# A change to a kernel

A Trainium2 kernel in Tile. Each change is traced through the code before it is run; then its result is given, and at the end why.

## The inputs

From the reference program:

~~~python
D_MODEL = 1024
BATCH = 1
SEQ = 256
DEPTH = 1
MEM_LEN = 256
CHUNK = 64
ML_HEADS = 4
ML_DV = D_MODEL // ML_HEADS
ML_DQK = ML_DV // 2
ML_QK_W = ML_HEADS * ML_DQK
ML_V_W = ML_HEADS * ML_DV
GDN_DK = 128
GDN_DV = 128
GDN_QK_HEADS = D_MODEL // GDN_DK
GDN_V_HEADS = 2 * GDN_QK_HEADS
GDN_QK_W = GDN_QK_HEADS * GDN_DK
GDN_V_W = GDN_V_HEADS * GDN_DV
GDN_CONV_CH = 2 * GDN_QK_W + GDN_V_W
CONV_K = 4
XA_HEADS = 4
XA_DH = D_MODEL // XA_HEADS
N_EXPERTS = 32
TOP_K = 4
D_EXPERT = D_MODEL
SWIGLU_LIMIT = 7.0
SWIGLU_ALPHA = 1.702
MOE_BLOCK = 256
DN_ALPHA = (2 * DEPTH) ** 0.25
DN_BETA = (8 * DEPTH) ** -0.25
LN_EPS = 1e-5
RMS_EPS = 1e-6
IN_SPLITS = (ML_QK_W, ML_QK_W, ML_V_W, ML_V_W, 2 * ML_HEADS,
             GDN_CONV_CH, GDN_V_W, GDN_V_HEADS, GDN_V_HEADS, D_MODEL, D_MODEL)
IN_W = sum(IN_SPLITS)
kernel_name = 'hybrid_mlstm_gdn_xattn_moe_deepnorm'
~~~

The reference program's inputs, by name, type and shape:

~~~text
x: float32 [1, 256, 1024]
mem: float32 [1, 256, 1024]
ln_in_g: float32 [1024]
ln_in_b: float32 [1024]
w_in: float32 [1, 1024, 11304]
ml_gate_bias: float32 [1, 8]
ml_norm_g: float32 [1, 1024]
gdn_conv_w: float32 [1, 4, 4096]
gdn_a_log: float32 [1, 16]
gdn_dt_bias: float32 [1, 16]
gdn_norm_g: float32 [1, 128]
w_branch_ml: float32 [1, 1024, 1024]
w_branch_gdn: float32 [1, 2048, 1024]
w_mix_out: float32 [1, 1024, 1024]
ln1_g: float32 [1, 1024]
ln1_b: float32 [1, 1024]
xa_wq: float32 [1, 1024, 1024]
xa_wk: float32 [1, 1024, 1024]
xa_wv: float32 [1, 1024, 1024]
xa_wo: float32 [1, 1024, 1024]
ln2_g: float32 [1, 1024]
ln2_b: float32 [1, 1024]
w_router: float32 [1, 1024, 32]
b_router: float32 [1, 32]
w_gu: float32 [1, 32, 1024, 2048]
b_gu: float32 [1, 32, 2048]
w_dn: float32 [1, 32, 1024, 1024]
b_dn: float32 [1, 32, 1024]
ln3_g: float32 [1, 1024]
ln3_b: float32 [1, 1024]
~~~

## The kernel

This version passes the check below. Parts that the changes do not touch are left out, as marked.

~~~python
from contextlib import ExitStack
import concourse.bass as bass
import concourse.tile as tile
from concourse import mybir
from concourse._compat import with_exitstack
F32 = mybir.dt.float32
F32R = mybir.dt.float32r
BF16 = mybir.dt.bfloat16
I32 = mybir.dt.int32
U32 = mybir.dt.uint32
AF = mybir.ActivationFunctionType
OP = mybir.AluOpType
AX = mybir.AxisListType
PSUM = bass.MemoryType.PSUM
DRAM = bass.MemoryType.DRAM
S = 256
D = 1024
KT = 8
CH = 64
NCH = S // CH
HQ = 8
HV = 16
MH = 4
NE = 32
CAP = 64
ALPHA = 2.0 ** 0.25
NEG = -1.0e30
RING1, RING2, RING3 = 6, 8, 6
RING = RING1 + RING2 + RING3
GM_AT = []
IY = 6
LN1Y = 1
GM_PRE = 3
MQ0, MK0, MV0, MO0, MIF0 = 0, 512, 1024, 2048, 3072
CV0, GZ0, GA0, GM0, GG0 = 3080, 7176, 9224, 9256, 10280
class Block:
    def __init__(self, w2d, r0, c0, x, tm=False, first=True, last=True, evac=None, before=None, after=None):
        self.w2d, self.r0, self.c0, self.x, self.tm = w2d, r0, c0, x, tm
        self.first, self.last, self.evac, self.before, self.after = first, last, evac, before, after
        self.ps, self.half_evac = None, None
@with_exitstack
def tile_layer(ctx: ExitStack, tc: tile.TileContext, A, out, stop=None):
# ... lines 43 to 47 left out
    const = ctx.enter_context(tc.tile_pool(name="const", bufs=1))
    keep = ctx.enter_context(tc.tile_pool(name="keep", bufs=1))
    dram = ctx.enter_context(tc.tile_pool(name="dram", bufs=1, space=DRAM))
    pctx = ctx.enter_context(ExitStack())
    psum = pctx.enter_context(tc.tile_pool(name="psum", bufs=1, space=PSUM))
    sm = ctx.enter_context(tc.tile_pool(name="small", bufs=2))
    rctx = ctx.enter_context(ExitStack())
    wpool = rctx.enter_context(tc.tile_pool(name="wpool", bufs=1, side="right"))
    actx = ctx.enter_context(ExitStack())
    act1 = actx.enter_context(tc.tile_pool(name="act1", bufs=6, side="right"))
    tmp = actx.enter_context(tc.tile_pool(name="tmp", bufs=9, side="right"))
    lctx = ctx.enter_context(ExitStack())
    act2 = lctx.enter_context(tc.tile_pool(name="act2", bufs=9))
    mk_pool = lctx.enter_context(tc.tile_pool(name="mix_small", bufs=1))
    def ps_proj(name):
        return psum.tile([128, 512], F32, name=name, tag="pp", bufs=3)
    def ps_misc(name):
        return psum.tile([128, 512], F32, name=name, tag="pt", bufs=5)
    def a1(shape, dt, name):
        return act1.tile(shape, dt, name=name, tag="a1")
    def a2(shape, dt, name):
        return act2.tile(shape, dt, name=name, tag="a2")
    def t2(shape, name, dt=F32):
        return tmp.tile(shape, dt, name=name, tag="t2")
    def bcast_row(dst, ap1d):
        nc.gpsimd.dma_start(dst, bass.AP(tensor=ap1d.tensor, offset=ap1d.offset, ap=[[0, 128], [1, D]]))
    def dump(t):
        nc.sync.dma_start(out[0].rearrange("(t p) d -> p t d", p=128), t)
    blocks = []
    sides = []
    def load(b):
        b.raw = wpool.tile([128, KT, 256], F32, name="w_raw", tag="w_raw", bufs=2)
        for kh in range(2):
            r0 = b.r0 + kh * 512
            nc.sync.dma_start(b.raw[:, 4 * kh:4 * kh + 4],
                              b.w2d[r0:r0 + 512, b.c0:b.c0 + 256].rearrange("(k p) c -> p k c", p=128))
        b.hi, b.lo = [], []
    def split_part(b, c):
        if b.tm:
            shape, raw = [128, 4, 256], b.raw[:, 4 * c:4 * c + 4]
        else:
            shape, raw = [128, KT, 128], b.raw[:, :, c * 128:(c + 1) * 128]
        sp = wpool.tile([128, 2] + shape[1:], F32R, name="w_sp", tag="w_sp", bufs=4)
        hi, lo = sp[:, 0], sp[:, 1]
        nc.scalar.copy(hi, raw)
        nc.vector.tensor_sub(lo, raw, hi)
        b.hi.append(hi)
        b.lo.append(lo)
    def half(b, c):
        xh, xl = b.x
        if b.ps is None:
            if b.last:
                b.ps = ps_proj("ps_proj").rearrange("p (c t) -> p c t", c=2)
            else:
                b.ps = [ps_proj("ps_proj0")[:, :256], ps_proj("ps_proj1")[:, :256]]
        cs = slice(c * 128, (c + 1) * 128)
        o = b.ps[c] if isinstance(b.ps, list) else b.ps[:, c]
        for k in range(KT):
            st, sp = b.first and k == 0, b.last and k == KT - 1
            if b.tm:
                wh, wl = b.hi[k // 4][:, k % 4], b.lo[k // 4][:, k % 4]
                nc.tensor.matmul(o, xh[:, k, cs], wh, start=st, stop=False, skip_group_check=True)
                nc.tensor.matmul(o, xh[:, k, cs], wl, start=False, stop=False, skip_group_check=True)
                nc.tensor.matmul(o, xl[:, k, cs], wh, start=False, stop=sp, skip_group_check=True)
            else:
                wh, wl = b.hi[c][:, k], b.lo[c][:, k]
                nc.tensor.matmul(o, wh, xh[:, k], start=st, stop=False, skip_group_check=True)
                nc.tensor.matmul(o, wh, xl[:, k], start=False, stop=False, skip_group_check=True)
                nc.tensor.matmul(o, wl, xh[:, k], start=False, stop=sp, skip_group_check=True)
    def step_sides():
        for g in list(sides):
            try:
                next(g)
            except StopIteration:
                sides.remove(g)
    def drain(g):
        if g in sides:
            for _ in g:
                pass
            sides.remove(g)
    def spawn(g):
        sides.append(g)
        try:
            next(g)
        except StopIteration:
            sides.remove(g)
        return g
    def run_blocks(seq, ahead=()):
        full = list(seq) + list(ahead)
        def get(i):
            return full[i] if i < len(full) else None
        prev = None
        for i, b in enumerate(seq):
            for c in range(2):
                if c == 0:
                    for j in (i, i + 1, i + 2):
                        nb = get(j)
                        if nb is not None and not hasattr(nb, "raw"):
                            load(nb)
                    while len(b.hi) < 2:
                        split_part(b, len(b.hi))
                nb = get(i + 1)
                if nb is not None and len(nb.hi) == c:
                    split_part(nb, c)
                if c == 0 and b.before:
                    b.before()
                if not b.first and c == 0:
                    b.ps = full[i - 1].ps if i else prev_ps
                half(b, c)
                if b.half_evac:
                    spawn(b.half_evac(b.ps[:, c], c))
                step_sides()
                if c == 0 and prev is not None and prev.last and prev.evac:
                    spawn(prev.evac(prev.ps))
                    prev = None
            prev = b
        if prev is not None and prev.evac:
            spawn(prev.evac(prev.ps))
    def evac_now(gen):
        for _ in gen:
            pass
    ident = const.tile([128, 128], F32, name="ident")
    imj = const.tile([128, 128], F32, name="imj")
    nc.gpsimd.iota(imj, pattern=[[1, 128]], base=0, channel_multiplier=-1, allow_small_or_imprecise_dtypes=True)
    nc.vector.tensor_scalar(ident, imj, 0.0, None, op0=OP.is_equal)
    ones = const.tile([128, 128], F32, name="ones")
    nc.vector.memset(ones, 1.0)
    eps_ln = const.tile([128, 1], F32, name="eps_ln")
    nc.vector.memset(eps_ln, 1e-5)
    eps_rms = const.tile([128, 1], F32, name="eps_rms")
    nc.vector.memset(eps_rms, 1e-6)
    mt = a1([128, 2, D], F32, "mem_t")
    for t in range(2):
        nc.sync.dma_start(mt[:, t], mem2[t * 128:(t + 1) * 128])
    hres = keep.tile([128, 2, D], F32, name="hres")
    gb_in = a2([128, 2, D], F32, "ln_in_gb")
    bcast_row(gb_in[:, 0], A["ln_in_g"])
    bcast_row(gb_in[:, 1], A["ln_in_b"])
    def ln_norm(gb, mv, split_t=False):
        sd = sm.tile([128, 2], F32, name="ln_sd")
        nc.scalar.activation(sd, mv[:, :, 1], AF.Sqrt, bias=eps_ln)
        rs = sm.tile([128, 2], F32, name="ln_rs")
        nc.vector.reciprocal(rs, sd)
        for t in range(2):
            nc.vector.scalar_tensor_tensor(hres[:, t], hres[:, t], mv[:, t, 0:1], gb[:, 0], op0=OP.subtract, op1=OP.mult)
            nc.vector.scalar_tensor_tensor(hres[:, t], hres[:, t], rs[:, t:t + 1], gb[:, 1], op0=OP.mult, op1=OP.add)
            yield
    def transpose_split(src, hi, lo):
        for kp in range(KT // 2):
            ps = ps_misc("ps_tr").rearrange("p (k t) -> p k t", k=2)
            for k in range(2):
                for t in range(2):
                    nc.tensor.transpose(ps[:, k, t * 128:(t + 1) * 128],
                                        src[:, t, (2 * kp + k) * 128:(2 * kp + k + 1) * 128], ident)
            nc.scalar.copy(hi[:, 2 * kp:2 * kp + 2], ps)
            nc.vector.tensor_sub(lo[:, 2 * kp:2 * kp + 2], ps, hi[:, 2 * kp:2 * kp + 2])
            yield
    def small_params():
        P = {}
        P["smif"] = mk_pool.tile([128, KT, 8], F32, name="smif")
        P["sgab"] = mk_pool.tile([128, KT, 32], F32, name="sgab")
        nc.gpsimd.dma_start(P["smif"], w_in[:, MIF0:MIF0 + 8].rearrange("(k p) c -> p k c", p=128))
        nc.gpsimd.dma_start(P["sgab"], w_in[:, GA0:GA0 + 32].rearrange("(k p) c -> p k c", p=128))
        rb = P["rb"] = mk_pool.tile([128, 2], F32, name="rb")
        nc.gpsimd.memset(rb, 0.0)
        def col(dst, ap, off, n, step):
            nc.gpsimd.dma_start(dst, bass.AP(tensor=ap.tensor, offset=ap.offset + off, ap=[[step, n], [1, 1]]))
# ... lines 215 to 225 left out
    P = small_params()
# ... lines 227 to 230 left out
    mask128 = mk_pool.tile([128, 128], F32, name="mask128")
    nc.vector.tensor_scalar(mask128, imj, 0.0, NEG, op0=OP.is_lt, op1=OP.mult)
    mask_t = mk_pool.tile([128, CH], F32, name="mask_t")
    mask_n = mk_pool.tile([128, CH], F32, name="mask_n")
    for par in range(2):
        q = slice(par * 64, par * 64 + 64)
        nc.vector.tensor_scalar(mask_t[q], imj[q, par * 64:par * 64 + 64], 0.0, NEG, op0=OP.is_lt, op1=OP.mult)
        nc.vector.tensor_scalar(mask_n[q], imj[q, par * 64:par * 64 + 64], 0.0, NEG, op0=OP.is_ge, op1=OP.mult)
    sel_m = mk_pool.tile([MH, MH, 128], F32, name="sel_m")
    nc.vector.tensor_copy(sel_m, ident[:MH, :MH][:, :, None].to_broadcast([MH, MH, 128]))
    sel_p = a2([16, HQ, 2, 64], F32, "sel_p")
    r16 = mk_pool.tile([16, 2, HQ], F32, name="r16")
    nc.vector.tensor_copy(r16, ident[:16, :16].rearrange("r (p h) -> r p h", p=2))
    nc.vector.tensor_copy(sel_p, r16.rearrange("r p h -> r h p")[:, :, :, None].to_broadcast([16, HQ, 2, 64]))
    rst = mk_pool.tile([96, 2, 3, HQ], F32, name="rst")
# ... lines 246 to 248 left out
    sgn = mk_pool.tile([128, 1], F32, name="sgn")
# ... lines 250 to 254 left out
    for par in range(2):
        nc.gpsimd.tensor_copy(wsm[:, :, 96 + 8 * par:104 + 8 * par], gab[:, :, 0, par])
        nc.gpsimd.tensor_copy(wsm[:, :, 32 + 8 * par:40 + 8 * par], gab[:, :, 1, par])
    hT_hi = a1([128, KT, S], F32R, "hT_hi")
    hT_lo = a1([128, KT, S], F32R, "hT_lo")
    memT_hi = a1([128, KT, S], F32R, "memT_hi")
    memT_lo = a1([128, KT, S], F32R, "memT_lo")
    kT_sp = a1([128, KT, S], F32, "kT_sp")
    kT_d = dram.tile([128, KT * S], F32, name="kT_d")
    C = {}
    def gen_ln_in():
        st = sm.tile([128, 2, 2, 6], F32, name="ln_st0")
        mv = sm.tile([128, 2, 2], F32, name="ln_mv0")
        for t in range(2):
            for i in range(2):
                nc.vector.bn_stats(st[:, t, i], hres[:, t, i * 512:(i + 1) * 512])
            nc.vector.bn_aggr(mv[:, t], st[:, t])
        yield
        yield from ln_norm(gb_in, mv)
        yield from transpose_split(hres, hT_hi, hT_lo)
    def ev_xk(u):
        def f(ps):
            nc.scalar.copy(kT_sp[:, 2 * u:2 * u + 2], ps)
            if u == 3:
                nc.gpsimd.dma_start(kT_d, kT_sp.rearrange("p k t -> p (k t)"))
            return
            yield
        return f
    def gen_rows():
        fac = mk_pool.tile([128, 1], F32, name="fac")
# ... lines 285 to 292 left out
        cw = C["cw"] = mk_pool.tile([128, 4, 32], F32, name="cw")
        nc.vector.tensor_copy(cw, pv[:, 0:128].rearrange("p (j t) -> p j t", j=4))
        ng = C["ng"] = mk_pool.tile([128, 9], F32, name="ng")
        nc.vector.tensor_copy(ng, pv[:, 128:137])
        yield
        ps = ps_misc("ps_small")
# ... lines 299 to 302 left out
        stack = C["stack"] = mk_pool.tile([96, S], F32, name="stack")
        nc.vector.memset(stack, 0.0)
        L = slice(64, 112)
        R = a2([128, 8, S], F32, "row_tmp")
# ... lines 307 to 318 left out
        nc.scalar.activation(sp_l[L], sp_w[L], AF.Ln)
        nc.vector.scalar_tensor_tensor(sp_u[L], sp_w[L], 1.0, sp_u[L], op0=OP.subtract, op1=OP.subtract)
        nc.vector.reciprocal(sp_w[L], sp_w[L])
        yield
        nc.vector.tensor_mul(sp_u[L], sp_u[L], sp_w[L])
# ... lines 324 to 338 left out
        mc = C["mc"] = mk_pool.tile([MH, S], F32, name="mc")
# ... lines 340 to 347 left out
        gcol = C["gcol"] = mk_pool.tile([128, NCH, 3, HQ], F32, name="gcol")
        nc.vector.tensor_copy(gcol, pg)
        edec = C["edec"] = mk_pool.tile([128, NCH, HQ], F32, name="edec")
        nc.vector.tensor_sub(edec, gcol[:, :, 2], gcol[:, :, 0])
        nc.scalar.activation(edec, edec, AF.Exp)
        egam = C["egam"] = mk_pool.tile([128, NCH, HQ], F32, name="egam")
# ... lines 354 to 364 left out
        egt = C["egt"] = mk_pool.tile([128, NCH, HV], F32, name="egt")
        nc.scalar.activation(egt, pe1, AF.Exp)
        mflo = C["mflo"] = mk_pool.tile([128, 2, MH], F32, name="mflo")
        nc.scalar.activation(mflo, pc[:, :, 1], AF.Exp, scale=-1.0)
        mcol = C["mcol"] = mk_pool.tile([128, 2, MH], F32, name="mcol")
        nc.vector.tensor_copy(mcol, pc[:, :, 0])
    def gen_decay():
# ... lines 372 to 376 left out
        for hp in range(4):
            pd = ps_misc("ps_dec").rearrange("p (h c i) -> p h c i", h=2, c=NCH)
            for k in range(2):
                nc.tensor.matmul(pd[:, k], sel_p[:, 2 * hp + k].rearrange("r a j -> r (a j)"), gam,
                                 start=True, stop=True)
            hs = slice(2 * hp, 2 * hp + 2)
            gc = gcol[:, :, 0, hs].rearrange("p c h -> p h c")
            nc.vector.tensor_tensor(e_t[:, hs], pd, gc[:, :, :, None].to_broadcast([128, 2, NCH, CH]), op=OP.subtract)
            ms = slice(8 * hp, 8 * hp + 8)
            nc.vector.scalar_tensor_tensor(en2[:, ms], et2[:, ms], -1.0, mask_n[:, None, :].to_broadcast([128, 8, CH]),
                                           op0=OP.mult, op1=OP.add)
            nc.vector.tensor_tensor(et2[:, ms], et2[:, ms], mask_t[:, None, :].to_broadcast([128, 8, CH]), op=OP.add)
            yield
        for hp in range(2):
            ms = slice(16 * hp, 16 * hp + 16)
            nc.scalar.activation(en2[:, ms], en2[:, ms], AF.Exp)
            nc.scalar.activation(et2[:, ms], et2[:, ms], AF.Exp)
    kq, vP, kdt = [], [], []
    ssk = mk_pool.tile([128, HQ, NCH], F32, name="ssk")
    ssq = mk_pool.tile([128, HQ, NCH], F32, name="ssq")
    b2 = mk_pool.tile([128, NCH, HQ], F32, name="b2")
    begam = mk_pool.tile([128, NCH, HQ], F32, name="begam")
    rbeta = mk_pool.tile([128, NCH, HQ], F32, name="rbeta")
    def conv_taps(ps, ch0):
        cw = C["cw"]
        y = t2([128, 2, S], "cv_y")
        for c in range(2):
            nc.scalar.activation(y[:, c], ps[:, c], AF.Copy, scale=cw[:, 3, ch0 + c:ch0 + c + 1])
        for j in range(1, 4):
            for c in range(2):
                nc.vector.scalar_tensor_tensor(y[:, c, j:], ps[:, c, :S - j], cw[:, 3 - j, ch0 + c:ch0 + c + 1],
                                               y[:, c, j:], op0=OP.mult, op1=OP.add)
        return y
    def ev_k(u, is_q):
        def f(ps):
            if not kq:
                for i in range(2):
                    kq.append(a2([128, 4, NCH, 2, CH], F32, f"kq{i}"))
                    kdt.append(a2([128, 4, NCH, 128], F32, f"kdt{i}"))
            y = conv_taps(ps, 2 * u + (0 if is_q else 8))
            yield
            kd = a1([128, 2, 8, 128], F32, "kdup")
            dup = kd[:, 0].rearrange("p (h c) (a i) -> p h c a i", h=2, a=2)
            nc.scalar.activation(dup.rearrange("p h c a i -> p (h c) a i"),
                                 y.rearrange("p h (c i) -> p (h c) i", i=CH)[:, :, None, :].to_broadcast([128, 8, 2, CH]),
                                 AF.Silu)
            g, h0 = u // 2, 2 * (u % 2)
            nc.gpsimd.tensor_copy(kq[g][:, h0:h0 + 2, :, int(is_q)].rearrange("p h c i -> p (h c) i"),
                                  dup[:, :, :, 0].rearrange("p h c i -> p (h c) i"))
            sq = kd[:, 1]
            nc.scalar.activation(sq, dup.rearrange("p h c a i -> p (h c) (a i)"), AF.Square)
            yield
            yield
            p = ps_misc("ps_sq")
            for m in range(8):
                nc.tensor.matmul(p[:, m:m + 1], sq[:, m], ones[:, 0:1], start=True, stop=True)
            nc.vector.tensor_copy((ssq if is_q else ssk)[:, 2 * u:2 * u + 2], p[:, 0:8].rearrange("p (h c) -> p h c", h=2))
            if is_q:
                return
            for hh in range(2):
                pk = ps_misc("ps_kt").rearrange("p (c d) -> p c d", c=NCH)
                for c in range(NCH):
                    nc.tensor.transpose(pk[:, c], dup[:, hh, c].rearrange("p a i -> p (a i)"), ident)
                for c in range(NCH):
                    nc.scalar.activation(kdt[g][:, h0 + hh, c], pk[:, c], AF.Copy,
                                         scale=C["edec"][:, c, 2 * u + hh:2 * u + hh + 1])
                yield
        return f
    def gen_kk():
        e_t, e_n, gcol = C["e_t"], C["e_n"], C["gcol"]
        t = sm.tile([128, NCH, HQ], F32, name="b2_t")
# ... lines 448 to 465 left out
    def gen_inv():
        a_n = C["e_n"]
        an2 = a_n.rearrange("p h c j -> p (h c) j")
        a_d = dram.tile([4, 32, 32, 32], F32, name="a_d")
# ... lines 470 to 479 left out
        for _ in range(4):
# ... lines 481 to 492 left out
        xt_d = dram.tile([4, 32, 32, 32], F32, name="xt_d")
        x_d = dram.tile([2, 32, 32, 32], F32, name="x_d")
# ... lines 495 to 504 left out
        for _ in range(IY):
# ... lines 506 to 525 left out
    def ev_v(u):
        def f(ps):
            if not vP:
                for i in range(2):
                    vP.append(a2([128, 4, NCH, 128], F32, f"vP{i}"))
            y = conv_taps(ps, 16 + 2 * u)
            yield
            vt = t2([128, NCH, 2, CH], "v_t")
            nc.scalar.activation(vt.rearrange("p c a i -> p a c i"), y.rearrange("p a (c i) -> p a c i", i=CH), AF.Silu)
            yield
            yield
            pv = ps_misc("ps_vt").rearrange("p (c d) -> p c d", c=NCH)
            for c in range(NCH):
                nc.tensor.transpose(pv[:, c], vt[:, c].rearrange("p a i -> p (a i)"), ident)
            for c in range(NCH):
                nc.scalar.activation(vP[u // 4][:, u % 4, c], pv[:, c], AF.Copy, scale=rbeta[:, c, u:u + 1])
            C["v_done"] = C.get("v_done", 0) + 1
        return f
    oss = mk_pool.tile([128, NCH, HQ], F32, name="oss")
    def gen_scan():
        x_t = C["x_t"].rearrange("p (h c) i -> p h c i", h=HQ)
        attn = C["e_t"]
        egam, egt = C["egam"], C["egt"]
        st = a2([128, HQ, 2, 128], F32, "state")
        for c in range(NCH):
            V = {}
            def key_state(g):
                gs = slice(4 * g, 4 * g + 4)
                p = ps_misc("ps_ks").rearrange("p (h d) -> p h d", h=4)
                for k in range(4):
                    for par in range(2):
                        nc.tensor.matmul(p[par * 64:par * 64 + 64, k], kq[g][:, k, c, 0], st[:, 4 * g + k, par],
                                         start=True, stop=True)
                t1 = t2([128, 4, 128], "sc_t")
                nc.vector.tensor_mul(t1, p, begam[:, c, gs][:, :, None].to_broadcast([128, 4, 128]))
                nc.vector.tensor_sub(vP[g][:, :, c], vP[g][:, :, c], t1)
            def solve(g):
                gs = slice(4 * g, 4 * g + 4)
                p = ps_misc("ps_vn").rearrange("p (h d) -> p h d", h=4)
                for k in range(4):
                    for par in range(2):
                        q = slice(par * 64, par * 64 + 64)
                        nc.tensor.matmul(p[q, k], x_t[q, 4 * g + k, c], vP[g][q, k, c], start=True, stop=True)
                V[g] = t2([128, 4, 128], "vn")
                nc.scalar.copy(V[g], p)
                if c:
                    p = ps_misc("ps_qs").rearrange("p (h d) -> p h d", h=4)
                    for k in range(4):
                        for par in range(2):
                            nc.tensor.matmul(p[par * 64:par * 64 + 64, k], kq[g][:, k, c, 1], st[:, 4 * g + k, par],
                                             start=True, stop=True)
                    nc.vector.tensor_mul(vP[g][:, :, c], p, egam[:, c, gs][:, :, None].to_broadcast([128, 4, 128]))
            def update(g):
                gs = slice(4 * g, 4 * g + 4)
                if c + 1 < NCH:
                    if c:
                        nc.vector.tensor_mul(st[:, gs], st[:, gs],
                                             egt[:, c, 8 * g:8 * g + 8].rearrange("p (h a) -> p h a", a=2)[:, :, :, None]
                                             .to_broadcast([128, 4, 2, 128]))
                    for par in range(2):
                        q = slice(par * 64, par * 64 + 64)
                        p = ps_misc("ps_ds").rearrange("p (h d) -> p h d", h=4)
                        for k in range(4):
                            nc.tensor.matmul(p[:, k], kdt[g][q, k, c], V[g][q, k], start=True, stop=True)
                        if c:
                            nc.vector.tensor_add(st[:, gs, par], st[:, gs, par], p)
                        else:
                            nc.vector.tensor_copy(st[:, gs, par], p)
            def output(g):
                gs = slice(4 * g, 4 * g + 4)
                o = vP[g][:, :, c]
                p = ps_misc("ps_o").rearrange("p (h d) -> p h d", h=4)
                for k in range(4):
                    for par in range(2):
                        q = slice(par * 64, par * 64 + 64)
                        nc.tensor.matmul(p[q, k], attn[q, 4 * g + k, c], V[g][q, k], start=True, stop=True)
                if c:
                    nc.vector.tensor_add(o, o, p)
                else:
                    nc.vector.tensor_copy(o, p)
                osq = t2([128, 4, 128], "o_sq")
# ... lines 607 to 621 left out
        t = sm.tile([128, NCH, HQ], F32, name="os_t")
        nc.vector.tensor_scalar(t, ssq.rearrange("p h c -> p c h"), 128e-6, 128e-12, op0=OP.mult, op1=OP.add)
        nc.vector.scalar_tensor_tensor(t, oss, 1.0 / 128.0, t, op0=OP.mult, op1=OP.add)
        nc.scalar.activation(t, t, AF.Sqrt)
        nc.vector.reciprocal(t, t)
        oT = C["oT"] = [a2([128, KT, S], F32, f"oT{g}") for g in range(2)]
        for g in range(2):
# ... lines 629 to 637 left out
    M = {}
    def ev_mqk(u):
        def f(ps):
            if "qk" not in M:
                M["qk"] = a1([128, 2, MH, S], F32, "mqk")
            nc.scalar.activation(M["qk"][:, u // 2, 2 * (u % 2):2 * (u % 2) + 2], ps, AF.Copy,
                                 scale=1.0 if u < 2 else 128.0 ** -0.5)
            return
            yield
        return f
    def ev_mv(u):
        def f(ps):
            if "v" not in M:
                M["v"] = a1([128, 2, MH, 256], F32, "mvt")
            nc.scalar.copy(M["v"][:, :, u], ps)
            return
            yield
        return f
    def gen_mlstm():
        mqk, mvt, mc, mcol, mflo = M["qk"], M["v"], C["mc"], C["mcol"], C["mflo"]
        hm = M["h"] = a1([128, 2, D], F32, "hm")
        v4 = mk_pool.tile([128, 3, MH, 2], F32, name="ml_v")
        E = {}
# ... lines 661 to 674 left out
        def values(hd):
# ... lines 676 to 678 left out
            for t in range(2):
                pj = [e[:, 0:128]] if t == 0 else [e[:, 128:256], e[:, 256:384]]
                for jt, p in enumerate(pj):
                    nc.tensor.matmul(pn[:, t], p, mvt[:, jt, hd], start=jt == 0, stop=jt == t)
# ... lines 683 to 686 left out
            nc.vector.tensor_max(d, d, mflo[:, :, hd])
            nc.vector.reciprocal(d, d)
            for t in range(2):
                nc.scalar.activation(hm[:, t, hd * 256:(hd + 1) * 256], pn[:, t], AF.Copy, scale=v4[:, 0, hd, t:t + 1])
# ... lines 691 to 700 left out
        yield
        nc.scalar.activation(v4[:, 2], v4[:, 1], AF.Sqrt, bias=eps_rms, scale=1.0 / 256.0)
        nc.vector.reciprocal(v4[:, 2], v4[:, 2])
        for hd in range(MH):
            for t in range(2):
                hh = hm[:, t, hd * 256:(hd + 1) * 256]
                nc.vector.tensor_scalar(hh, hh, v4[:, 2, hd, t:t + 1], None, op0=OP.mult)
    def ev_gm(u):
        def f(ps):
            if "gm" not in M:
                M["gm"] = a1([128, KT, S], F32, "gm")
            nc.scalar.activation(M["gm"][:, 2 * u:2 * u + 2], ps, AF.Sigmoid)
            return
            yield
        return f
    def ev_mo(u):
        def f(ps):
            drain(M["gen"])
            if "hT" not in M:
                M["hT"] = (a1([128, KT, S], F32R, "hmT_hi"), a1([128, KT, S], F32R, "hmT_lo"))
            hi, lo = M["hT"]
            hm, ng = M["h"], C["ng"]
            sg = t2([128, 2, S], "gate_s")
            nc.scalar.activation(sg, ps, AF.Sigmoid)
            yield
            p = ps_misc("ps_hmT").rearrange("p (k t) -> p k t", k=2)
            for k in range(2):
                for t in range(2):
                    nc.tensor.transpose(p[:, k, t * 128:(t + 1) * 128],
                                        hm[:, t, (2 * u + k) * 128:(2 * u + k + 1) * 128], ident)
            for k in range(2):
                nc.vector.scalar_tensor_tensor(sg[:, k], p[:, k], ng[:, 2 * u + k:2 * u + k + 1], sg[:, k],
                                               op0=OP.mult, op1=OP.mult)
            ks = slice(2 * u, 2 * u + 2)
            nc.scalar.copy(hi[:, ks], sg)
            nc.vector.tensor_sub(lo[:, ks], sg, hi[:, ks])
        return f
    def ev_yml(u):
        def f(ps):
            m = M["gm"][:, 2 * u:2 * u + 2]
            nc.vector.tensor_mul(m, m, ps)
            return
            yield
        return f
    og = []
    def ev_gz(u):
        def f(ps):
            drain(C["scan"])
            if len(og) <= u // 4:
                og.append((a2([128, KT, S], F32R, f"og_hi{u // 4}"), a2([128, KT, S], F32R, f"og_lo{u // 4}")))
            sg = t2([128, 2, S], "gate_s")
            nc.scalar.activation(sg, ps, AF.Silu)
            hi, lo = og[u // 4]
            ks = slice(2 * (u % 4), 2 * (u % 4) + 2)
            nc.vector.tensor_mul(sg, sg, C["oT"][u // 4][:, ks])
            yield
            nc.scalar.copy(hi[:, ks], sg)
            nc.vector.tensor_sub(lo[:, ks], sg, hi[:, ks])
# ... lines 759 to 761 left out
    def ev_gg(u):
        def f(ps):
            gg_s[u] = t2([128, 2, S], "gg_s")
            nc.scalar.activation(gg_s[u], ps, AF.Sigmoid)
            return
            yield
        return f
    def ev_yg(u):
        def f(ps):
            if not mT:
                mT.extend([a1([128, KT, S], F32R, "mT_hi"), a1([128, KT, S], F32R, "mT_lo")])
            sg = gg_s[u]
            ks = slice(2 * u, 2 * u + 2)
            for c in range(2):
                nc.vector.tensor_mul(sg[:, c], sg[:, c], ps[c])
            nc.vector.tensor_add(sg, sg, M["gm"][:, ks])
            nc.scalar.copy(mT[0][:, ks], sg)
            nc.vector.tensor_sub(mT[1][:, ks], sg, mT[0][:, ks])
            return
            yield
        return f
    LN = {}
    def ev_res(which, u, normed=None):
        def f(ps, t):
            if which not in LN:
                LN[which] = (sm.tile([128, 2, 4, 6], F32, name=f"ln_st{which}"), sm.tile([128, 2, 4], F32, name=f"ln_mv{which}"))
            st, mv = LN[which]
            cs = slice(u * 256, (u + 1) * 256)
            nc.vector.scalar_tensor_tensor(hres[:, t, cs], hres[:, t, cs], ALPHA, ps, op0=OP.mult, op1=OP.add)
            nc.vector.bn_stats(st[:, t, u], hres[:, t, cs])
            if u == 3:
                nc.vector.bn_aggr(mv[:, t, 0:2], st[:, t])
                nc.scalar.activation(mv[:, t, 2:3], mv[:, t, 1:2], AF.Sqrt, bias=eps_ln)
                nc.vector.reciprocal(mv[:, t, 3:4], mv[:, t, 2:3])
                nc.vector.tensor_scalar(hres[:, t], hres[:, t], mv[:, t, 0:1], mv[:, t, 3:4], op0=OP.subtract, op1=OP.mult)
                if normed:
                    normed(t)
            return
            yield
        return f
    xh = (hT_hi, hT_lo)
    wbm, wbg = A["w_branch_ml"][0], A["w_branch_gdn"][0]
    seq = [Block(A["xa_wk"][0], 0, u * 256, (memT_hi, memT_lo), evac=ev_xk(u)) for u in range(4)]
    conv = []
    for u, is_q in ((0, 1), (1, 1), (0, 0), (2, 1), (1, 0), (3, 1), (2, 0), (3, 0)):
        conv.append(Block(w_in, 0, CV0 + (0 if is_q else 1024) + u * 256, xh, evac=ev_k(u, bool(is_q))))
    side_m = ([Block(w_in, 0, MQ0 + u * 256, xh, evac=ev_mqk(u)) for u in range(4)] +
              [Block(w_in, 0, MV0 + u * 256, xh, tm=True, evac=ev_mv(u)) for u in range(4)])
    for u in range(8):
        conv.append(Block(w_in, 0, CV0 + 2048 + u * 256, xh, evac=ev_v(u)))
        conv.append(side_m[u])
        if u in GM_AT:
            conv.append(Block(w_in, 0, GM0 + GM_AT.index(u) * 256, xh, evac=ev_gm(GM_AT.index(u))))
    gm_b = [Block(w_in, 0, GM0 + u * 256, xh, evac=ev_gm(u)) for u in range(len(GM_AT), 4)]
    ph2 = gm_b[:GM_PRE] + [Block(w_in, 0, MO0 + u * 256, xh, evac=ev_mo(u)) for u in range(4)] + gm_b[GM_PRE:]
    yml = [Block(wbm, 0, u * 256, None, evac=ev_yml(u)) for u in range(4)]
    gz = [Block(w_in, 0, GZ0 + u * 256, xh, evac=ev_gz(u)) for u in range(8)]
    br = []
    for u in range(4):
        br.append(Block(w_in, 0, GG0 + u * 256, xh, evac=ev_gg(u)))
        br.append(Block(wbg, 0, u * 256, None, last=False))
        br.append(Block(wbg, 1024, u * 256, None, first=False, evac=ev_yg(u)))
    mix = [Block(A["w_mix_out"][0], 0, u * 256, None, tm=True) for u in range(4)]
    for u in range(4):
        mix[u].half_evac = ev_res(1, u)
    load(seq[0])
    for t in range(2):
        nc.sync.dma_start(hres[:, t], x2[t * 128:(t + 1) * 128])
    for _ in transpose_split(mt, memT_hi, memT_lo):
        pass
    for c in range(2):
        split_part(seq[0], c)
    g_ln = spawn(gen_ln_in())
    run_blocks(seq, conv[:2])
    drain(g_ln)
    g_rows = spawn(gen_rows())
    conv[0].before = None
    def start_kk():
        def g():
            yield from gen_kk()
            yield from gen_inv()
            while C.get("v_done", 0) < HQ:
                yield
            yield from gen_scan()
        C["scan"] = spawn(g())
    conv[10].before = start_kk
    def start_decay():
        spawn(gen_decay())
    conv[5].before = start_decay
    run_blocks(conv, ph2[:2])
    for g in list(sides):
        if g is not C["scan"]:
            drain(g)
    M["gen"] = spawn(gen_mlstm())
    run_blocks(ph2, yml[:2])
    for g in list(sides):
        if g is not C["scan"]:
            drain(g)
    for b in yml:
# ... lines 861 to 864 left out
        drain(g)
    for u in range(4):
        br[3 * u + 1].x = og[0]
        br[3 * u + 2].x = og[1]
    run_blocks(br, mix[:2])
    for g in list(sides):
        drain(g)
    for b in mix:
        b.x = mT
    XA = {}
    def gen_mem2():
        mt2 = a1([128, 2, D], F32, "mem_t2")
        nc.gpsimd.dma_start(mt2, mem2.rearrange("(t p) d -> p t d", p=128))
        XA["m_hi"] = a1([128, KT, S], F32R, "memT2_hi")
        XA["m_lo"] = a1([128, KT, S], F32R, "memT2_lo")
        gb1 = XA["gb1"] = a1([128, 2, D], F32, "ln1_gb")
        bcast_row(gb1[:, 0], A["ln1_g"])
        bcast_row(gb1[:, 1], A["ln1_b"])
        for _ in range(3):
            yield
        yield from transpose_split(mt2, XA["m_hi"], XA["m_lo"])
    g_mem = spawn(gen_mem2())
    xv_b = [Block(A["xa_wv"][0], 0, u * 256, None, tm=True) for u in range(4)]
    xq_b = [Block(A["xa_wq"][0], 0, u * 256, None) for u in range(4)]
    wo_b = [Block(A["xa_wo"][0], 0, u * 256, None, tm=True) for u in range(4)]
    for u in range(4):
        wo_b[u].half_evac = ev_res(2, u)
    run_blocks(mix, xv_b[:2])
    drain(g_mem)
    for g in list(sides):
        drain(g)
    for b in xv_b:
        b.x = (XA["m_hi"], XA["m_lo"])
    lctx.close()
    late = ctx.enter_context(tc.tile_pool(name="late", bufs=1, reuse_waits="tile"))
    ring1 = ctx.enter_context(tc.tile_pool(name="ring1", bufs=RING1, reuse_waits="tile"))
    xctx = ctx.enter_context(ExitStack())
    xa2 = xctx.enter_context(tc.tile_pool(name="xa2", bufs=3, reuse_waits="tile"))
    def ax(shape, dt, name):
        return xa2.tile(shape, dt, name=name, tag="ax")
    W = {"n": 0, "pool2": None, "t": {}}
    def load_expert_tile():
# ... lines 907 to 912 left out
        if r < RING1:
            w = ring1.tile([128, 2 * D], F32, name="ew1", tag="ew1")
        elif r < RING1 + RING2:
            w = W["pool2"].tile([128, 2 * D], F32, name="ew2", tag="ew2")
        elif r < RING1 + RING2 + 2:
            w = wpool.tile([128, 2 * D], F32, name="ew3", tag="w_raw", bufs=2)
        else:
            w = wpool.tile([128, 2 * D], F32, name="ew4", tag="w_sp", bufs=4)
        if i < 8:
            nc.sync.dma_start(w, A["w_gu"][0, e, i * 128:(i + 1) * 128, :])
        else:
            k = i - 8
            nc.sync.dma_start(w.rearrange("p (k c) -> p k c", k=2),
                              A["w_dn"][0, e, k * 256:(k + 1) * 256, :].rearrange("(k p) c -> p k c", p=128))
        W["t"][e, i] = w
    gbr = late.tile([32, 128], F32, name="gbr")
    for i, nm in enumerate(("ln1_g", "ln1_b", "ln2_g", "ln2_b")):
        nc.gpsimd.dma_start(gbr[8 * i:8 * i + 8], A[nm].rearrange("o (k p) -> (o k) p", p=128))
    gbc = late.tile([128, 32], F32, name="gbc")
    wr = late.tile([128, KT, NE], F32, name="wr")
    nc.gpsimd.dma_start(wr, A["w_router"][0].rearrange("(k p) e -> p k e", p=128))
    br = late.tile([128, 1], F32, name="br")
    nc.gpsimd.memset(br, 0.0)
    nc.gpsimd.dma_start(br[0:NE], A["b_router"].rearrange("o e -> e o"))
    bgu = late.tile([128, 512], F32, name="bgu")
    for g in range(4):
        nc.gpsimd.dma_start(bgu[g * 32:(g + 1) * 32], A["b_gu"][0, :, g * 512:(g + 1) * 512])
    bdn = late.tile([64, 512], F32, name="bdn")
    for g in range(2):
        nc.gpsimd.dma_start(bdn[g * 32:(g + 1) * 32], A["b_dn"][0, :, g * 512:(g + 1) * 512])
    io32 = late.tile([128, NE], F32, name="io32")
    nc.gpsimd.iota(io32, pattern=[[1, NE]], base=0, channel_multiplier=0, allow_small_or_imprecise_dtypes=True)
    io64 = late.tile([128, CAP], F32, name="io64")
    nc.gpsimd.iota(io64, pattern=[[1, CAP]], base=0, channel_multiplier=0, allow_small_or_imprecise_dtypes=True)
    tri = late.tile([128, 128], BF16, name="tri")
    nc.vector.tensor_scalar(tri, imj, 0.0, None, op0=OP.is_gt)
    ones_b = late.tile([128, 128], BF16, name="ones_b")
    nc.vector.memset(ones_b, 1.0)
    def affine_col(dst, src, k, on_act, c0=16):
        g, b = gbc[:, c0 + k:c0 + k + 1], gbc[:, c0 + 8 + k:c0 + 9 + k]
        if on_act:
            nc.scalar.activation(dst, src, AF.Identity, bias=b, scale=g)
        else:
            nc.vector.tensor_scalar(dst, src, g, b, op0=OP.mult, op1=OP.add)
    def gen_ln1():
        pg2 = ps_misc("ps_g2")
        nc.tensor.transpose(pg2[:, :32], gbr, ident[:32, :32])
        nc.vector.tensor_copy(gbc, pg2[:, :32])
        hi = XA["h_hi"] = a1([128, KT, S], F32R, "h1T_hi")
        lo = XA["h_lo"] = a1([128, KT, S], F32R, "h1T_lo")
        for _ in range(LN1Y):
            yield
        for kp in range(KT // 2):
            ps = ps_misc("ps_tr").rearrange("p (k t) -> p k t", k=2)
            for t in range(2):
                for k in range(2):
                    nc.tensor.transpose(ps[:, k, t * 128:(t + 1) * 128],
                                        hres[:, t, (2 * kp + k) * 128:(2 * kp + k + 1) * 128], ident)
            h = t2([128, 2, S], "h1T")
            for k in range(2):
                affine_col(h[:, k], ps[:, k], 2 * kp + k, bool(k), 0)
            nc.scalar.copy(hi[:, 2 * kp:2 * kp + 2], h)
            nc.vector.tensor_sub(lo[:, 2 * kp:2 * kp + 2], h, hi[:, 2 * kp:2 * kp + 2])
            yield
        kT = XA["kT"] = a1([128, KT, S], F32, "kT")
        nc.gpsimd.dma_start(kT.rearrange("p k t -> p (k t)"), kT_d)
        gb1 = XA["gb1"]
        for t in range(2):
            yield
            nc.vector.tensor_mul(hres[:, t], hres[:, t], gb1[:, 0])
            yield
            nc.vector.tensor_add(hres[:, t], hres[:, t], gb1[:, 1])
    def ev_xv(u):
        def f(ps):
            if "v" not in XA:
                XA["v"] = a1([128, 2, D], F32, "xv")
            nc.scalar.copy(XA["v"][:, :, u * 256:(u + 1) * 256], ps)
            return
            yield
        return f
    def attention(hd, q):
        kT = XA["kT"]
        if "o" not in XA:
            XA["o"] = (ax([128, KT, S], F32R, "xoT_hi"), ax([128, KT, S], F32R, "xoT_lo"))
        pss = ps_misc("ps_xs").rearrange("p (t m) -> p t m", t=2)
        pb = t2([128, 2, S], "x_p")
        v4 = sm.tile([128, 2, 4], F32, name="x_v")
# ... lines 1000 to 1004 left out
        for t in range(2):
            nc.scalar.activation(pb[:, t], pss[:, t], AF.Exp, bias=v4[:, t, 0:1], accum_out=v4[:, t, 1:2])
        nc.vector.reciprocal(v4[:, :, 2], v4[:, :, 1])
        for t in range(2):
            nc.vector.tensor_scalar(pb[:, t], pb[:, t], v4[:, t, 2:3], None, op0=OP.mult)
# ... lines 1010 to 1018 left out
        for d in range(2):
            for m in range(2):
                c0 = hd * 256 + d * 128
                nc.tensor.matmul(po[:, d], XA["v"][:, m, c0:c0 + 128], pT[:, m], start=m == 0, stop=m == 1)
        ks = slice(2 * hd, 2 * hd + 2)
        nc.scalar.copy(XA["o"][0][:, ks], po)
        nc.vector.tensor_sub(XA["o"][1][:, ks], po, XA["o"][0][:, ks])
    def ev_xq(u):
        def f(ps):
            q = t2([128, 2, S], "x_q")
            nc.scalar.activation(q, ps, AF.Copy, scale=1.0 / 16.0)
            yield
            yield from attention(u, q)
        return f
    for u in range(4):
        xv_b[u].evac = ev_xv(u)
        xq_b[u].evac = ev_xq(u)
    def fetch():
        if W["n"] < RING1:
            load_expert_tile()
    def fetch2():
        while W["n"] < RING1 + RING2:
            load_expert_tile()
    for b in xv_b + xq_b:
        b.before = fetch
    wo_b[1].before = fetch2
    g_ln1 = spawn(gen_ln1())
    run_blocks(xv_b[:3], xq_b[:2])
    while "kT" not in XA:
        next(g_ln1)
    for b in xq_b:
        b.x = (XA["h_hi"], XA["h_lo"])
    run_blocks(xq_b, xv_b[3:] + wo_b[:1])
    run_blocks(xv_b[3:], wo_b[:2])
    for g in list(sides):
        drain(g)
    for b in wo_b:
        b.x = XA["o"]
    while W["n"] < RING1:
        load_expert_tile()
    if stop == "h1":
        dump(hres)
        return
    actx.close()
    W["pool2"] = ring2 = ctx.enter_context(tc.tile_pool(name="ring2", bufs=RING2, side="right", reuse_waits="tile"))
    run_blocks(wo_b)
    while W["n"] < RING:
        load_expert_tile()
    z = hres
    h2T = ax([128, KT, S], F32, "h2T")
    for kp in range(KT // 2):
        ps = ps_misc("ps_h2T").rearrange("p (k t) -> p k t", k=2)
# ... lines 1071 to 1080 left out
    lgT = sm.tile([128, S], F32, name="lgT", bufs=1)
# ... lines 1082 to 1087 left out
    moe = ctx.enter_context(tc.tile_pool(name="moe", bufs=1, reuse_waits="tile"))
    mt2 = ctx.enter_context(tc.tile_pool(name="moe_tmp", bufs=6, reuse_waits="tile"))
    psum = ctx.enter_context(tc.tile_pool(name="psum2", bufs=1, space=PSUM, reuse_waits="tile"))
    def m2(shape, name, dt=F32):
        return mt2.tile(shape, dt, name=name, tag="t2")
    def ps_x(name):
        return psum.tile([128, 512], F32, name=name, tag="px", bufs=2)
    def ps_gu(name):
        return psum.tile([128, 512], F32, name=name, tag="pgu", bufs=2)
    pacc = [[psum.tile([128, 512], F32, name=f"pacc{t}{n}") for n in range(2)] for t in range(2)]
    lg = moe.tile([128, 2, NE], F32, name="lg")
    nc.vector.tensor_reduce(lg, pl2.rearrange("p t g e -> p t e g"), axis=AX.X, op=OP.add)
    top = moe.tile([128, 2, 8], F32, name="top")
    tix = moe.tile([128, 2, 8], U32, name="tix")
# ... lines 1102 to 1104 left out
    tif = moe.tile([128, 2, 8], F32, name="tif")
    nc.vector.tensor_copy(tif, tix)
    oh4 = moe.tile([128, 2, 4, NE], F32, name="oh4")
# ... lines 1108 to 1110 left out
    rtd = moe.tile([128, 2, NE], F32, name="rtd")
    nc.vector.tensor_reduce(rtd, oh4.rearrange("p t k e -> p t e k"), axis=AX.X, op=OP.add)
    rtb = moe.tile([128, 2, NE], BF16, name="rtb")
# ... lines 1114 to 1120 left out
    pos = moe.tile([128, 2, NE], F32, name="pos")
    nc.vector.scalar_tensor_tensor(pos, pp[:, 0:2], 1.0, rtd, op0=OP.add, op1=OP.mult)
    nc.vector.tensor_scalar(pos, pos, -1.0, None, op0=OP.add)
    EB = 2
    XG = {}
    def gather(b):
        oh = mt2.tile([128, 2, EB, CAP], F32, name="oh", tag="oh", bufs=2)
# ... lines 1128 to 1131 left out
        xg = mt2.tile([128, KT, EB, CAP], F32, name="xg", tag="xg", bufs=2)
# ... lines 1133 to 1142 left out
    cnt = moe.tile([128, NE], F32, name="cnt")
    nc.vector.tensor_copy(cnt, pp[:, 2])
    gather(0)
    w4 = moe.tile([128, 2, 4], F32, name="w4")
    wsum = moe.tile([128, 2, 2], F32, name="wsum")
    nc.vector.tensor_tensor(w4, top[:, :, 0:4], top[:, :, 0:1].to_broadcast([128, 2, 4]), op=OP.subtract)
    nc.scalar.activation(w4, w4, AF.Exp)
    nc.vector.tensor_reduce(wsum[:, :, 0], w4, axis=AX.X, op=OP.add)
    nc.vector.reciprocal(wsum[:, :, 1], wsum[:, :, 0])
    nc.vector.tensor_mul(w4, w4, wsum[:, :, 1:2].to_broadcast([128, 2, 4]))
    for t in range(2):
        nc.vector.tensor_mul(oh4[:, t], oh4[:, t], w4[:, t][:, :, None].to_broadcast([128, 4, NE]))
    gate = moe.tile([128, 2, NE], F32, name="gate")
    nc.vector.tensor_reduce(gate, oh4.rearrange("p t k e -> p t e k"), axis=AX.X, op=OP.add)
    ov = moe.tile([128, NE], F32, name="ov")
    nc.vector.tensor_scalar(ov, cnt, float(CAP), None, op0=OP.is_gt)
    zr32 = moe.tile([128, NE], F32, name="zr32")
    nc.vector.memset(zr32, 0.0)
    rank = moe.tile([128, NE], F32, name="rank")
    nc.vector.tensor_tensor_scan(rank, zr32, ov, 0.0, op0=OP.add, op1=OP.add)
    nov = moe.tile([1, 1], I32, name="nov")
    nc.vector.tensor_copy(nov, rank[0:1, NE - 1:NE])
    gov = moe.tile([128, 2, NE], F32, name="gov")
    nc.vector.scalar_tensor_tensor(gov, pos, float(CAP), gate, op0=OP.is_ge, op1=OP.mult)
    def expert_biases():
# ... lines 1168 to 1174 left out
        for t in range(2):
            for n in range(2):
                q = slice(n * 32, n * 32 + 32)
                nc.tensor.matmul(pacc[t][n], gT[q, t * 128:(t + 1) * 128], bdn[q], start=True, stop=False,
                                 skip_group_check=True)
    def swiglu(pg, pu):
        g = m2([128, 512], "sw_g")
        nc.vector.tensor_scalar(g, pg, 7.0, None, op0=OP.min)
        sg = m2([128, 512], "sw_s")
        nc.scalar.activation(sg, g, AF.Sigmoid, scale=1.702)
        u = m2([128, 512], "sw_u")
        nc.vector.tensor_scalar(u, pu, 7.0, -7.0, op0=OP.min, op1=OP.max)
        nc.vector.scalar_tensor_tensor(g, u, 1.0, g, op0=OP.add, op1=OP.mult)
        nc.vector.tensor_mul(g, g, sg)
        return g
    def combine(e, ct, y):
        for t in range(2):
            for n in range(2):
                q = slice(n * 64, n * 64 + 64)
                nc.tensor.matmul(pacc[t][n], ct[q, t * 128:(t + 1) * 128], y[q], start=False, stop=e == NE - 1,
                                 skip_group_check=True)
    def overflow(acc, ovt, brow, ovw):
        hT, aT = ovt[:, 0], ovt[:, 1]
        cur = moe.tile([128, 1], F32, name="cur")
        nc.vector.memset(cur, 1.0)
        sel = moe.tile([128, NE], F32, name="ov_sel")
        gc = moe.tile([128, 4], F32, name="ov_gc")
        scr = moe.tile([128, NE], F32, name="ov_scr")
        eid = moe.tile([1, 1], I32, name="ov_eid")
# ... lines 1204 to 1252 left out
    def expert(e):
# ... lines 1254 to 1257 left out
        og = mt2.tile([128, 2, 2, CAP], F32, name="ohg", tag="t1", bufs=3)
# ... lines 1259 to 1290 left out
        ct = mt2.tile([128, S], F32, name="ct", tag="t1", bufs=3)
        nc.vector.tensor_copy(ct, pc[:, :S])
        py = ps_x("ps_y")
# ... lines 1294 to 1301 left out
    for e in range(NE):
        while W["n"] < min(NE * 12, 12 * (e + 1) + RING):
            load_expert_tile()
        if e == NE - 1:
            acc = ring1.tile([128, 2, D], F32, name="acc", tag="ew1")
            gb2 = ring1.tile([128, 2, D], F32, name="ln2_gb", tag="ew1")
            bcast_row(gb2[:, 0], A["ln2_g"])
            bcast_row(gb2[:, 1], A["ln2_b"])
            gb3 = ring2.tile([128, 2, D], F32, name="ln3_gb", tag="ew2")
# ... lines 1311 to 1315 left out
            ovt = ring2.tile([128, 2, KT, 128], F32, name="ov_t", tag="ew2")
            brow = ring2.tile([128, 2 * D], F32, name="ov_b", tag="ew2")[0:1]
            ovw = [ring2.tile([128, 2 * D], F32, name="ov_w", tag="ew2") for _ in range(2)]
# ... lines 1319 to 1325 left out
    st3 = moe.tile([128, 2, 2, 6], F32, name="ln_st3")
    mv3 = moe.tile([128, 2, 2], F32, name="ln_mv3")
    sd3 = moe.tile([128, 2], F32, name="ln_sd3")
# ... lines 1329 to 1338 left out
_INS = ['x', 'mem', 'ln_in_g', 'ln_in_b', 'w_in', 'ml_gate_bias', 'ml_norm_g', 'gdn_conv_w', 'gdn_a_log',
# ... lines 1340 to 1342 left out
def kernel(**inputs):
# ... lines 1344 to 1350 left out
    for name in _INS:
        a = _np.ascontiguousarray(inputs[name])
        arrays[f"in_{name}_dram"] = a
        aps[name] = nc.dram_tensor(f"in_{name}_dram", a.shape, _mybir.dt.from_np(a.dtype), kind="ExternalInput").ap()
    out = nc.dram_tensor("out_0_dram", (1, S, D), _mybir.dt.from_np(_np.dtype("float32")), kind="ExternalOutput").ap()
# ... lines 1356 to 1360 left out
~~~

## The check

Each version is built for the chip and then run in the instruction-level simulator with its race detector on. The run must end, and the outputs must be finite and agree with the reference within bounds. A version can fail by a data race, a semaphore race, a deadlock, NaN or inf, wrong values, a read of memory that it has not written, or a refusal by the build. The simulator fills memory that was never written with NaN and refuses most reads of bytes that still belong to an earlier tile. Tile gives a tile its slot at its first write; tiles of one tag take their slots in the order in which the code first writes them, while other ready work may be reordered; a deadlock over slots is found when the kernel is built.

## Change 1, to the kernel above

~~~diff
--- before.py
+++ after.py
@@ -96,7 +96,7 @@
     def half(b, c):
         xh, xl = b.x
         if b.ps is None:
-            if b.last:
+            if b.last and not b.half_evac:
                 b.ps = ps_proj("ps_proj").rearrange("p (c t) -> p c t", c=2)
             else:
                 b.ps = [ps_proj("ps_proj0")[:, :256], ps_proj("ps_proj1")[:, :256]]
@@ -154,12 +154,12 @@
                 if not b.first and c == 0:
                     b.ps = full[i - 1].ps if i else prev_ps
                 half(b, c)
-                if b.half_evac:
-                    spawn(b.half_evac(b.ps[:, c], c))
                 step_sides()
                 if c == 0 and prev is not None and prev.last and prev.evac:
                     spawn(prev.evac(prev.ps))
                     prev = None
+                if b.half_evac:
+                    b.half_evac(b.ps[c], c)
             prev = b
         if prev is not None and prev.evac:
             spawn(prev.evac(prev.ps))
@@ -781,23 +781,26 @@
             yield
         return f
     LN = {}
-    def ev_res(which, u, normed=None):
-        def f(ps, t):
+    def ev_res(which, u):
+        def f(ps, t=slice(0, 2)):
             if which not in LN:
                 LN[which] = (sm.tile([128, 2, 4, 6], F32, name=f"ln_st{which}"), sm.tile([128, 2, 4], F32, name=f"ln_mv{which}"))
-            st, mv = LN[which]
             cs = slice(u * 256, (u + 1) * 256)
             nc.vector.scalar_tensor_tensor(hres[:, t, cs], hres[:, t, cs], ALPHA, ps, op0=OP.mult, op1=OP.add)
-            nc.vector.bn_stats(st[:, t, u], hres[:, t, cs])
-            if u == 3:
-                nc.vector.bn_aggr(mv[:, t, 0:2], st[:, t])
-                nc.scalar.activation(mv[:, t, 2:3], mv[:, t, 1:2], AF.Sqrt, bias=eps_ln)
-                nc.vector.reciprocal(mv[:, t, 3:4], mv[:, t, 2:3])
-                nc.vector.tensor_scalar(hres[:, t], hres[:, t], mv[:, t, 0:1], mv[:, t, 3:4], op0=OP.subtract, op1=OP.mult)
-                if normed:
-                    normed(t)
+            for i in (range(2) if u < 3 else [t]):
+                nc.vector.bn_stats(LN[which][0][:, i, u], hres[:, i, cs])
             return
             yield
+        return f
+    def ev_norm(which):
+        def f(ps, t):
+            for _ in ev_res(which, 3)(ps, t):
+                pass
+            st, mv = LN[which]
+            nc.vector.bn_aggr(mv[:, t, 0:2], st[:, t])
+            nc.scalar.activation(mv[:, t, 2:3], mv[:, t, 1:2], AF.Sqrt, bias=eps_ln)
+            nc.vector.reciprocal(mv[:, t, 3:4], mv[:, t, 2:3])
+            nc.vector.tensor_scalar(hres[:, t], hres[:, t], mv[:, t, 0:1], mv[:, t, 3:4], op0=OP.subtract, op1=OP.mult)
         return f
     xh = (hT_hi, hT_lo)
     wbm, wbg = A["w_branch_ml"][0], A["w_branch_gdn"][0]
@@ -821,9 +824,8 @@
         br.append(Block(w_in, 0, GG0 + u * 256, xh, evac=ev_gg(u)))
         br.append(Block(wbg, 0, u * 256, None, last=False))
         br.append(Block(wbg, 1024, u * 256, None, first=False, evac=ev_yg(u)))
-    mix = [Block(A["w_mix_out"][0], 0, u * 256, None, tm=True) for u in range(4)]
-    for u in range(4):
-        mix[u].half_evac = ev_res(1, u)
+    mix = [Block(A["w_mix_out"][0], 0, u * 256, None, tm=True, evac=ev_res(1, u) if u < 3 else None) for u in range(4)]
+    mix[3].half_evac = ev_norm(1)
     load(seq[0])
     for t in range(2):
         nc.sync.dma_start(hres[:, t], x2[t * 128:(t + 1) * 128])
@@ -877,18 +879,14 @@
         nc.gpsimd.dma_start(mt2, mem2.rearrange("(t p) d -> p t d", p=128))
         XA["m_hi"] = a1([128, KT, S], F32R, "memT2_hi")
         XA["m_lo"] = a1([128, KT, S], F32R, "memT2_lo")
-        gb1 = XA["gb1"] = a1([128, 2, D], F32, "ln1_gb")
-        bcast_row(gb1[:, 0], A["ln1_g"])
-        bcast_row(gb1[:, 1], A["ln1_b"])
         for _ in range(3):
             yield
         yield from transpose_split(mt2, XA["m_hi"], XA["m_lo"])
     g_mem = spawn(gen_mem2())
     xv_b = [Block(A["xa_wv"][0], 0, u * 256, None, tm=True) for u in range(4)]
     xq_b = [Block(A["xa_wq"][0], 0, u * 256, None) for u in range(4)]
-    wo_b = [Block(A["xa_wo"][0], 0, u * 256, None, tm=True) for u in range(4)]
-    for u in range(4):
-        wo_b[u].half_evac = ev_res(2, u)
+    wo_b = [Block(A["xa_wo"][0], 0, u * 256, None, tm=True, evac=ev_res(2, u) if u < 3 else None) for u in range(4)]
+    wo_b[3].half_evac = ev_norm(2)
     run_blocks(mix, xv_b[:2])
     drain(g_mem)
     for g in list(sides):
@@ -976,7 +974,11 @@
             yield
         kT = XA["kT"] = a1([128, KT, S], F32, "kT")
         nc.gpsimd.dma_start(kT.rearrange("p k t -> p (k t)"), kT_d)
-        gb1 = XA["gb1"]
+        gb1 = ax([128, 2, D], F32, "ln1_gb")
+        bcast_row(gb1[:, 0], A["ln1_g"])
+        bcast_row(gb1[:, 1], A["ln1_b"])
+        for _ in range(6):
+            yield
         for t in range(2):
             yield
             nc.vector.tensor_mul(hres[:, t], hres[:, t], gb1[:, 0])
~~~

### Trace

1. Hunks in order.
 - `half`: a block that is `last` and has `half_evac` now takes two `pp` tiles, each cut to 256 columns.
 - `run_blocks`: the `half_evac` call moves behind `step_sides()` and the previous block's evacuation. It becomes a plain call on `b.ps[c]`.
 - `ev_res`: `t` defaults to `slice(0, 2)`, and the statistics loop runs over halves. The normalisation moves into the new `ev_norm`.
 - `mix` and `wo_b`: u = 0..2 use `evac`; u = 3 uses `half_evac = ev_norm(...)`.
 - `gen_mem2` loses the `a1` tile `ln1_gb`. `gen_ln1` makes it from `ax` (3 slots), fills it by two gpsimd DMAs and adds six yields.

2. PSUM shapes for u < 3. `mix[0]` has `last=True` and no `half_evac`, so `b.ps` is one bank viewed `p (c t) -> p c t`, [128, 2, 256]. In the `tm` branch `o = b.ps[:, c]` receives `xh[:, k, cs]` against `wh`, so c is the token half and the columns are the 256 outputs. The evacuation is `spawn(prev.evac(prev.ps))` with t = slice(0, 2), so `hres[:, t, cs]` is [128, 2, 256], matching `ps`. Operands are SBUF, immediate `ALPHA` and PSUM: one PSUM tensor, which the Trainium skill's PSUM page allows for VectorE.

3. Does the second half's `start=True` in that shared bank damage the first half? By the Trainium skill's PSUM page, `first_mm` clears bits and not data over the bank. Half 0 has finished all its 24 matmuls (8 k, three each) before half 1 begins, so nothing more accumulates there and its sums stay.

4. PSUM for u = 3. `b.ps` is a list, so `o = b.ps[c] if isinstance(b.ps, list)` gives [128, 256]. `half_evac(b.ps[c], c)` passes the same region. Slots of `pp` (3): mix0, mix1, mix2 take the three; `ps_proj0` is first written in block 3, c = 0, and needs mix0's bank, whose evacuation was issued in block 1 at c = 0. `ps_proj1` is first written at c = 1 and needs mix1's bank, evacuated in block 2 at c = 0. Neither wait points forward, so no slot cycle forms. The following `xv_b[0]` takes mix2's bank, read out in block 3 at c = 0.

5. Is `hres` complete when `ev_norm` normalises row half 0? Trips of `run_blocks(mix, ...)`:
 - Block 1, c = 0: after its matmuls, evac of mix0 updates both halves of columns 0:256 and writes `st[:, 0, 0]` and `st[:, 1, 0]`.
 - Block 2, c = 0: evac of mix1, u = 1.
 - Block 3, c = 0: evac of mix2, u = 2, then `prev = None`, and only then `half_evac(b.ps[0], 0)`. It updates 768:1024 of t = 0, writes `st[:, 0, 3]` and aggregates all four.
 - Block 3, c = 1: the same for t = 1.
 Had the call stayed in its former place, `st[:, 0, 2]` would have been unwritten; the moved lines settle that. Each `st` entry has a writer before `bn_aggr`.

6. Is `ev_norm`'s `f` really executed? It contains no yield, so `b.half_evac(b.ps[c], c)` runs its body at the call. Inside, `ev_res(which, 3)` returns a generator function; `for _ in ...: pass` exhausts it. `LN[which]` was created at u = 0, and `st, mv = LN[which]` is read after that. With u = 3 the loop is `[t]`, an integer index. At the end of the loop `prev` is mix3 with `evac=None`, so the tail spawns nothing. The same walk holds for `wo_b` with key 2, which has its own tile names `ln_st2` and `ln_mv2`.

7. New name for gamma and beta. The printed reader of `XA["gb1"]` was `gen_ln1`, now replaced by a local `gb1`. The two `bcast_row` calls write `gb1[:, 0]` and `gb1[:, 1]`, each 1024 wide, before the `tensor_mul` and `tensor_add` that read them. Tile supplies the semaphore from the gpsimd DMA to VectorE. The shape [128, 2, 1024] F32 is 8 KiB per partition, the size of [128, 8, 256] F32, so the `ax` slot does not grow.

8. Slots of `ax`. First writes in code order: `ln1_gb` in `gen_ln1`, then `xoT_hi`, `xoT_lo` in `attention`, then `h2T`. Three fit at once; `h2T` is the fourth and needs one released. `ln1_gb`'s last read is the second `tensor_add` of `gen_ln1`, which needs `hres`, `gb1` and no later tile. Could it be unissued at `h2T`? `for g in list(sides): drain(g)` before `wo_b` runs finishes it. Part of `attention` is left out, so any `ax` use there is not seen.

9. Do the six yields disturb the schedule? `spawn` brings `gen_ln1` to the `LN1Y` yield. Three `xv` blocks give six steps: four `kp` trips, then the step that makes `kT` and issues the gb1 DMAs and halts at the first added yield, then the second. So `"kT" not in XA` is already false, and `h_hi` and `h_lo` exist before `xq_b` gets its `x`. The eight `xq` steps take the remaining four yields, then the yield of t = 0, its multiply, its add, and the multiply of t = 1. The last `xv` block steps the final add. All of it comes before the first `wo_b` evacuation adds to `hres`, so `hres` carries gamma and beta in time.

10. Slots of `a1` (6). With `ln1_gb` gone, the tiles live around the `xq` blocks are memT2_hi, memT2_lo, h1T_hi, h1T_lo, xv and kT: six, with `mem_t2` finished after its transposes. Thus `kT` no longer has to wait for a release by the gamma tile. On the gpsimd queue the gb1 DMAs follow the `kT` DMA. That one waits only for finished older tiles and for `kT_d`, written long before, so nothing behind it feeds its wait.

11. The `xa2` pool reuses memory closed by `lctx.close()`. `ln1_gb` now becomes its first occupant, and `reuse_waits="tile"` is the same pool option under which `xoT_hi` was placed. The former tenants belong to blocks that precede in the code, all drained before the close, so the DMA's waits have their increments.

12. Engine legality of the rest: `bn_stats` on 256 columns, `bn_aggr` on [128, 4, 6], Sqrt with `eps_ln`, `reciprocal`, and `tensor_scalar` with two [128, 1] F32 scalars keep their former operands. The PSUM reader of `ps_proj0` and the matmuls into `ps_proj1` are now in different banks.

13. Weighing: no fault emerged. The riskiest new access is `ln1_gb` in an `ax` slot later taken by `h2T`; the `drain(g)` loop before `wo_b`, with Tile's slot release, closes it. The statistics order is closed by the call placed after `spawn(prev.evac(prev.ps))`. The forecast is a pass, with the left-out lines of `attention` the residual doubt.

Verdict before the run: it passes the check (chance of passing: 90 in 100).

### Result

The version passed the check.

## Why change 1 passed

A near version read memory that it had not written, or went out of bounds:

~~~text
RuntimeError: Attempt to read data for sbuf tensor ln_st1_5443 (id: 356) accessed memory that's partially uninitialized
~~~

From that version to this one:

~~~diff
--- before.py
+++ after.py
@@ -155,10 +155,10 @@
                     b.ps = full[i - 1].ps if i else prev_ps
                 half(b, c)
-                if b.half_evac:
-                    b.half_evac(b.ps[c], c)
                 step_sides()
                 if c == 0 and prev is not None and prev.last and prev.evac:
                     spawn(prev.evac(prev.ps))
                     prev = None
+                if b.half_evac:
+                    b.half_evac(b.ps[c], c)
             prev = b
         if prev is not None and prev.evac:
~~~

The delicate place is block 3 of `run_blocks(mix, ...)` at c = 0. `mix[0]` to `mix[2]` are now evacuated one block late, by `spawn(prev.evac(prev.ps))` in the next block's c = 0 trip. `mix[3]` is evacuated in its own trip by `ev_norm(1)`, whose `nc.vector.bn_aggr(mv[:, t, 0:2], st[:, t])` reads all four column groups of `st[:, 0]`. Group 2 is written only by mix2's late evacuation in that same trip, so `b.half_evac(b.ps[c], c)` must stand behind it.

The near version called it before `step_sides()`. Groups 0, 1 and 3 of row half 0 were then written and group 2 was not. The message names `ln_st1_5443` as "partially uninitialized", which fits; `bn_aggr` is likely the reader, since the message names no instruction. The rule comes from the message and the check: in the simulator a VectorE instruction such as `bn_aggr` may not read unwritten SBUF. That order would also normalise `hres` before columns 512:768 were updated; no run shows this value error.

The kernel before the change called `half_evac` in the early place safely, because all four `mix` blocks used it and each group was written in its own block. At c = 1 the late evacuation has already run. `wo_b` follows the same path with key 2.

On a chip. No chip run of this version is shown, and a pass in the simulator leaves that open.

The trace in hindsight. The forecast was right. Step 5 decided it: it walked blocks 1 to 3 and named `st[:, 0, 2]` as the entry that the former call position would leave unwritten, which is what the near run's message fits. The step count in step 9 recounts correctly: six steps in the three `xv` blocks, eight in `xq`, and the final add in the last `xv` block. Step 8 left unseen `ax` use in `attention` open; the pass settles that the slots suffice. Step 11 rested on where the pools are placed, which the printed code does not show, and the pass shows no fault there.

To carry over. When some blocks of a loop are evacuated one trip late and the last one in its own trip, check that the late evacuation is called before the last block's aggregate reads what it writes.
